# A change to a kernel

A Trainium2 kernel in raw Bass. Each change is traced through the code before it is run; then its result is given, and at the end why.

## The inputs

From the reference program:

~~~python
D_MODEL = 1024
BATCH = 1
SEQ = 256
DEPTH = 2
CHUNK = 64
Q_BLOCK = 128
NORM_EPS = 1e-6
DA_HEADS = 4
DA_DK = 64
DA_DV = 2 * DA_DK
HG_HEADS = 4
HG_DK = 128
HG_DV = 128
ML_HEADS = 4
ML_DK = 128
ML_DV = 128
ML_CONV = 4
N_BRANCH = 3
BRANCH_W = 512
D_FF = 2816
N_EXPERTS = 8
TOP_K = 2
N_DENSE = (DEPTH + 1) // 2
N_MOE = DEPTH // 2
A_QK = DA_HEADS * DA_DK
COLS = (('a_q1', A_QK), ('a_q2', A_QK), ('a_k1', A_QK), ('a_k2', A_QK),
        ('a_v', DA_HEADS * DA_DV),
        ('b_q', HG_HEADS * HG_DK), ('b_f', HG_HEADS * HG_DK),
        ('b_i', HG_HEADS * HG_DV), ('b_g', HG_HEADS * HG_DV),
        ('c_qk', 2 * ML_HEADS * ML_DK), ('c_v', ML_HEADS * ML_DV),
        ('c_o', ML_HEADS * ML_DV), ('c_i', ML_HEADS), ('c_f', ML_HEADS),
        ('gate', N_BRANCH * D_MODEL))
COL_NAMES = tuple(n for n, _ in COLS)
COL_OFFSETS = tuple(int(v) for v in np.cumsum([s for _, s in COLS])[:-1])
D_IN = sum(s for _, s in COLS)
HEAD_DIM = 64
BLOCK = 128
def setup_inputs(seed=0):
    out = dict(first_inputs(seed))
    for name, value in second_inputs(seed + 1).items():
        if name != "x":
            out[name + "_2"] = value
    return out
def setup_inputs(seed=0):
    import zlib
    import numpy as np
    out = dict(_drawn_inputs(seed))
    spreads = {}
    factors = {'norm1_w': 4.677,
     'norm2_w': 2.999,
     'c_conv_b': 6.889,
     'a_qnorm_w': 8.0,
     'a_knorm_w': 7.431,
     'a_lambda_q1': 4.753,
     'a_lambda_k1': 4.701,
     'a_lambda_q2': 5.926,
     'a_lambda_k2': 5.13,
     'a_subln_w': 8.0,
     'b_lb_logits': 3.675,
     'b_gnorm_w': 8.0,
     'c_igate_b': 64.0,
     'c_norm_w': 8.0,
     'moe_router_b': 6.972,
     'norm_g_2': 8.0,
     'fox_q_norm_2': 8.0,
     'fox_k_norm_2': 8.0,
     'dsw_q_norm_2': 8.0,
     'dsw_k_norm_2': 8.0}
    for name, (base, spread) in spreads.items():
        noise = np.random.default_rng([zlib.crc32(name.encode()), seed]).standard_normal(out[name].shape)
        drawn = base * np.exp(spread * noise) if base else spread * noise
        out[name] = __import__('jax').numpy.asarray(drawn.astype(out[name].dtype))
    for name, factor in factors.items():
        out[name] = (out[name] * factor).astype(out[name].dtype)
    return out
~~~

## The kernel

This version passes the check below. Parts that the changes do not touch are left out, as marked.

~~~python
import math
from contextlib import ExitStack, contextmanager
import numpy as np
import concourse.bass as bass
from concourse import mybir
F32 = mybir.dt.float32
I32 = mybir.dt.int32
ACT = mybir.ActivationFunctionType
ALU = mybir.AluOpType
X = mybir.AxisListType.X
P = 128
D = 1024
KC = D // P
T = 2
S = T * P
DEPTH = 2
UNIT = 2048
UC = UNIT // KC
RING = 11
RING_MIX = 7
RING_DSW = 6
WC = 2 * UC
KH = KC // 2
D_FF = 2816
FG = D_FF // UC
NE = 8
EXPERT_UNITS = 3 * FG
CAP = 96
# ... lines 29 to 37 left out
NEG = -1e30
HEADS = 4
# ... lines 40 to 45 left out
LEAD = (1, 4, 6)
# ... lines 47 to 56 left out
DSW_BLOCKS = ((0, 1), (3, 2))
DSW_WIDE = 4
SUMMED = ("act", "dve", "act", "act", "dve", "dve", "act")
# ... lines 60 to 65 left out
SHIFTED = ("n10", "n20", "n11", "n21")
# ... lines 67 to 69 left out
def dsw_units(q):
    first = summed_units(*DSW_BLOCKS[0]) if q else [(kh, b) for b in DSW_BLOCKS[0] for kh in range(2)]
# ... lines 72 to 90 left out
FFN_PARTS = [([(0, j) for j in range(20, 24)] + [(1, j) for j in range(24)])[(3 * g + 1) * (g > 0):3 * g + 4]
             for g in range(FG - 1)]
def stream_plan():
    def mixer(l):
        first = [("lead" if j in LEAD else "mod", l, j) for j in range(8)] if l == 0 else []
        pairs = [(name, l, j + o) for j in range(8) for name, o in (("b", 0), ("part", 8))[:2 - l]]
        parts = [("gate", 0, 8), ("branch", 0, 2)]
# ... lines 98 to 102 left out
    def ffn(name, e):
# ... lines 104 to 109 left out
    before = mixer(0) + ffn("f", 0) + mixer(1)
    experts = [u for e in range(NE) for u in ffn("m", e)]
    after = [("fox", 0, 4 * q + j) for q in range(QUADS) for j in FOX_ORDER] + [("foxo", 0, j) for j in range(4)]
    after += [("dsw", 0, 10 * q + j) for q in range(QUADS) for j in range(10)] + [("dswo", 0, j) for j in range(4)]
    return before, experts, after
def ring_plan():
    before, experts, after = stream_plan()
    experts = experts * (1 + len(PASSES))
    fills, last, out = [0] * RING, [None] * RING, []
    at, freed, order = 0, {"part": 0, "": 0}, list(range(RING_MIX))
    for name, l, j in before + experts + after:
        in_ffn = name[:2] in ("w1", "w2", "w3") or (name == "part" and (l == 1 or j >= 20))
        n = RING if in_ffn else RING_DSW if name[:3] == "dsw" else RING_MIX
        if out and n != kind:
            order, at = sorted(range(min(n, RING_MIX)), key=lambda s: last[s][0]), 0
# ... lines 125 to 135 left out
class Count:
    def __init__(self, sem):
        self.sem, self.n, self.turn = sem, 0, 0
    def more(self, n=1):
        self.n += n
        return self.sem, self.n + self.turn
    def at(self, n):
# ... lines 143 to 151 left out
            assert c.n - start[c] == n, (c.sem, c.n - start[c], n)
            c.turn, c.n = 0, start[c] + n * times
def two_blocks(nc, stream, cols_d, rows_d, bgate_d, x_d, pos_d, out_d, stop=None):
    n_before, n_experts, n_after = (len(u) for u in stream_plan())
# ... lines 156 to 161 stand in the diff
    parts_at = {p: n for n, p in enumerate(parts_order)}
    parts_by = {g: [(l, j // 4) for l, j in (FFN_PARTS[g - 2] if g >= 2 else []) if j % 4 == 3] for g in range(FG)}
    ctx = ExitStack()
    with ctx:
# ... lines 166 to 169 left out
        ring = sb("ring", P, RING, UNIT)
        W = ring[:, RING_MIX:RING, :].rearrange("p a b -> p (a b)")
        x = sb("x_rows", P, T, D)
        hT = sb("hT", P, KC, S)
        RW = 2560
        RA = sb("RA", P, T, RW)
        RB = sb("RB", P, T, RW)
        YT = sb("YT", P, 3, HEADS, S)
# ... lines 178 to 193 left out
        cond = sb("cond", P, KC)
# ... lines 195 to 227 left out
        ps = ctx.enter_context(nc.psum_tensor("ps", [P, 8, 512], F32))
        PART = [part_sum[:, :], QT2[:, 2048:3072]]
# ... lines 230 to 240 left out
        landed = [sem(f"landed{s}") for s in range(RING)]
        unit_done = sem("unit_done")
# ... lines 243 to 282 left out
        def bank_of(eng, key, turn=None):
            bank, s, v = full[key]
            eng.wait_ge(s, v if turn is None else turn * gain[s] + v)
            return bank
# ... lines 287 to 295 left out
        B_E, B_KP, B_B, B_Q, B_QP, B_K = (heads_T(a) for a in (0, 1024, 2048, 3072, 4096, 5632))
# ... lines 297 to 315 left out
        D_QT = [a.rearrange("p (v s) -> p v s", v=12) for a in (W[:, 0:3072], QT2[:, :])]
        OG = YT[:, :, :, :].rearrange("p b h s -> p (b h s)")[:, 0:T * D].rearrange("p (t d) -> p t d", t=T)
        S_TOP = part_sum[:, :].rearrange("p (i k s) -> p i k s", i=2, k=KH)
        S_LOW = YT[:, 2, :, :].rearrange("p h s -> p (h s)").rearrange("p (i k s) -> p i k s", i=2, k=KH)
# ... lines 320 to 327 stand in the diff
        def unit_k(s, k):
            return ring[:, s, k % KH * WC:(k % KH + 1) * WC]
        def unit_half(s, i):
            return by_k(ring[:, s, i * 2 * WC:(i + 1) * 2 * WC])
        gate_h = RA[:, 0, 0:1024].rearrange("p (n c) -> p n c", n=2)
        actT = RA[:, 1, 0:1024].rearrange("p (n k s) -> p n k s", n=2, k=2)
# ... lines 334 to 340 stand in the diff
        pick = flatY[:, 2 * D:2 * D + S].rearrange("p (t s) -> p t s", t=T)
        back = flatY[:, 2 * D + S:2 * D + 2 * S].rearrange("p (t s) -> p t s", t=T)
        pairs = [part_sum[:, 128 * i:128 * (i + 1)].rearrange("p (t i e) -> p t i e", t=T, i=NE) for i in range(2)]
        route = lambda o, n: small[:, o:o + T * n].rearrange("p (t e) -> p t e", t=T)
# ... lines 345 to 350 left out
        def _(pe):
# ... lines 352 to 354 left out
            from_dve, from_act = Count(dve_gave_pe), Count(act_gave_pe)
            freed = {}
            state = {"unit": 0, "U": 0, "T": 0, "S": 0}
            def free(bank):
                if bank in freed:
                    c, n = freed[bank]
                    pe.wait_ge(*c.at(n))
            def taken_by(who, banks, key, parts=1):
                c = took[who]
                for i in range(parts):
                    c.more()
                    ticket[key, i] = (who, c.n)
                for b in banks:
                    freed[b] = (c, c.n)
                ticket[key] = (who, c.n)
            def need(key):
                who, n = ticket[key]
                pe.wait_ge(*took[who].at(n))
# ... lines 373 to 380 left out
            def landed_unit(turn=None, base_fill=None):
                u = state["unit"]
                state["unit"] += 1
                s, fill, _ = plan[u]
                if turn is None:
                    pe.wait_ge(landed[s], 16 * fill)
                else:
                    pe.wait_ge(landed[s], turn * (16 * 3) + 16 * fill)
                return s
            def skip_unit():
                state["unit"] += 1
            def rows_unit(who, key, turn=None, tiles=T, lhs=None):
# ... lines 393 to 399 left out
                m.then_inc(unit_done, 1)
# ... lines 401 to 410 left out
            def columns_unit(who, key):
                s = landed_unit()
                b = next_bank("U")
                for c in range(2):
                    m = columns(s, b, c, 0, T)
                m.then_inc(unit_done, 1)
                unit_full(who, [b], key)
# ... lines 418 to 434 left out
            def lead_units(tag, units, by_columns=False, order=(0, 1)):
# ... lines 436 to 440 left out
                at = [(landed_unit(), next_bank("U")) for _ in units]
                for t in order:
                    if t == order[1]:
                        norm_turn(tag, t)
                    for i, ((s, b), (who, key)) in enumerate(zip(at, units)):
# ... lines 446 to 450 left out
                        if t == order[1]:
                            m.then_inc(unit_done, 1)
                            unit_full(who, [b], key)
            def unit_full(who, banks, key):
                done.more()
                full[key] = (banks[0], unit_done, done.n)
                taken_by(who, banks, key)
            def finish(m, who, banks, key, parts=1, later=False):
                c, sem_ = (for_dve, burst_for_dve) if who == "dve" else (for_act, burst_for_act)
                for m_ in m if isinstance(m, list) else [m]:
                    c.more()
                    m_.then_inc(sem_, 1)
                full[key] = (banks[0], sem_, c.n)
                if not later:
                    taken_by(who, banks, key, parts)
# ... lines 466 to 470 left out
            def norm_turn(tag, t):
                pe.wait_ge(*from_dve.more())
                ticket[tag, "rows", t] = from_dve.n
                for g in range(2):
                    transposes("act" if g and tag in SHIFTED else "dve", (tag, t, g),
                               [RB[:, t, (4 * g + i) * P:(4 * g + i + 1) * P] for i in range(4)],
                               parts=4 if tag in SHIFTED else 1)
            def mod_spread(l, part):
                pe.wait_ge(part_done, len(LEAD) + 4 * parts_at[l, part] + 4)
                acc = PART[parts_at[l, part] % 2]
                if part in (2, 5):
                    for i in range(2):
                        b = next_bank("T")
                        m = pe.matmul(ps[:, b, :], ones[:, :], acc[:, 512 * i:512 * (i + 1)],
                                      start=True, stop=True)
                        finish(m, "dve", [b], ("modp", l, part, i))
                else:
                    b = next_bank("T")
                    for i in range(8):
                        ms = [pe.matmul(ps[o:o + 64, b, i:i + 1], acc[:, i * P + o:i * P + o + 64], ones[:, 0:1],
                                        start=True, stop=True) for o in (0, 64)]
                    finish(ms, "dve", [b], ("modp", l, part, 0))
# ... lines 493 to 499 left out
            def mod(l, units):
                for j in units:
# ... lines 502 to 511 left out
                    m.then_inc(unit_done, 1)
                    unit_full("dve", [b], ("mod", l, j))
            def diff_attention(l):
# ... lines 515 to 551 left out
                else:
# ... lines 553 to 557 left out
                    m.then_inc(unit_done, 1)
# ... lines 559 to 579 left out
            def hgrn(l):
                Qb, Kb, Qp, Kp, att, attx = B_Q, B_K, B_QP, B_KP, B_ATT, B_ATTX
                columns_unit("act", ("c", l, 0))
                for n in range(len(LEVELS) + 1):
# ... lines 584 to 596 left out
                    for i, (t, h) in enumerate(ATT):
                        at = {1: [(h % 2, 0, 1)], 2: [(j, j, j + 1) for j in (0, 2)]}.get(
# ... lines 599 to 633 left out
            def mlstm(l):
# ... lines 635 to 637 left out
                pe.wait_ge(*from_act.more())
# ... lines 639 to 650 left out
                pe.wait_ge(*from_act.more())
# ... lines 652 to 657 left out
                for h in range(HEADS):
# ... lines 659 to 661 left out
                    if h % 2:
                        m.then_inc(unit_done, 1)
# ... lines 664 to 672 left out
            def merge(l, br):
                need(("yT", l, br, T - 1))
                for j in range(2):
# ... lines 676 to 681 left out
                    m.then_inc(unit_done, 1)
                    unit_full("dve", [b, b + 1], ("branch", l, br, j))
            def project(tag, src_ready, then=None):
# ... lines 685 to 689 left out
                at = []
                for t in range(T):
                    need((tag, t, 1))
                    for j in range(4):
# ... lines 694 to 704 left out
                        if t:
                            m.then_inc(unit_done, 1)
# ... lines 707 to 763 left out
            def back_to_tokens():
                for n in range(2):
                    pe.wait_ge(*from_dve.more())
                    for t in range(T):
                        b = (6, 0)[t] + n
                        free(b)
                        m = pe.matmul(ps[:, b, :], back[0:CAP, t, :], slot_rows[0:CAP, n * 512:(n + 1) * 512],
# ... lines 771 to 782 stand in the diff
                            for k in range(2):
                                m = pe.matmul(ps[:, 4 + 2 * t + n, :], actT[:, g % 2, k, t * P:(t + 1) * P],
                                              ring[:, s, k * D + n * 512:k * D + n * 512 + 512],
                                              start=g == 0 and k == 0, stop=g == FG - 1 and k == 1)
                    if only == [0]:
                        return m
                    m.then_inc(unit_done, 1)
                    done.more()
                    full["y", l, 1] = (4, unit_done, done.n)
                for g in range(FG):
# ... lines 793 to 810 stand in the diff
                        mod_spread(*part)
                    m = down(g, s1, [0])
                    for_dve.more()
                    m.then_inc(burst_for_dve, 1)
                    full["y", l, 0] = (4, burst_for_dve, for_dve.n)
                    taken_by("dve", [4, 5], ("y", l, 0))
# ... lines 817 to 820 left out
            def expert_unit(who, key, turn):
                s = landed_unit(turn)
                b = next_bank("U")
                for c in range(2):
                    for k in range(KC):
                        for j in range(2):
# ... lines 827 to 829 left out
                            if c and k == KC - 1:
                                m.then_inc(unit_done, 1)
# ... lines 832 to 835 left out
            def expert_down(l, g, turn):
# ... lines 837 to 850 left out
                for g_, s_ in kept:
                    for k in range(2):
                        for j in range(4):
                            m = pe.matmul(ps[32 * j:32 * (j + 1), 5, 0:256], actT_e[:, g_ % 3, k, WIDE:CAP],
                                          ring[:, s_, k * D + 256 * j:k * D + 256 * (j + 1)], **flags(g_, k))
                            if k and g_ == g:
                                m.then_inc(unit_done, 1)
# ... lines 858 to 875 left out
            def ffn(l):
# ... lines 877 to 939 left out
            sums = Count(sums_made)
            def summed_product(key, i):
# ... lines 942 to 946 left out
                s11, _, s22, s21 = (u[0] for u in units)
                b = next_bank("U")
                if i in (0, 1):
                    s, fill, _ = units[0 if i == 0 else 3]
                    pe.wait_ge(landed[s], 16 * fill)
                in_place = key[0] != "dsw"
                if i in ((2, 3, 6) if in_place else (2, 4, 6)):
                    pe.wait_ge(*sums.more())
                left = {0: lambda k: hT[:, k, 0:P], 1: lambda k: hT[:, KH + k, 0:P], 6: lambda k: hT[:, KH + k, P:S]}
                side = {2: 1, 3: 0, 4: 2, 5: 3}
# ... lines 957 to 967 left out
                if i in (UNIT_ENDS_IN_PLACE if in_place else UNIT_ENDS):
                    m.then_inc(unit_done, 1)
# ... lines 970 to 972 left out
            def wide_half(key, t, kh, last):
# ... lines 974 to 982 left out
                if last:
                    m.then_inc(unit_done, 1)
# ... lines 985 to 990 left out
            def attention(groups, tag, name, steps, qk, val, turn, then=None):
# ... lines 992 to 1027 left out
                def half(qd, j, t):
# ... lines 1029 to 1033 left out
                    if t == T - 1:
                        m.then_inc(unit_done, 1)
# ... lines 1036 to 1048 left out
                def out_part(t, halves_, ks):
                    while len(at) < 4:
                        at.append(landed_unit())
                    for i in halves_:
                        b = i if t else 5 + 2 * i
                        for k in ks:
# ... lines 1055 to 1059 left out
                            if t == 0 and k == 3:
                                m.then_inc(unit_done, 1)
# ... lines 1062 to 1066 left out
                        else:
                            m.then_inc(unit_done, 1)
# ... lines 1069 to 1226 left out
        def _(sp):
# ... lines 1228 to 1254 left out
            def expert_loads(base):
                with sp.Fori(0, NE - 1) as i:
                    for k in range(EXPERT_UNITS):
                        s = plan[base + RING + k][0]
                        sp.wait_ge(unit_done, i * EXPERT_INCS + plan[base + RING + k][2][2])
                        sp.dma_start(ring[:, s, :],
                                     stream[bass.ds(i * EXPERT_UNITS + (n_before + RING + k), 1), :, :]
                                     .squeeze(0)).then_inc(landed[s], 16)
                for k in range((NE - 1) * EXPERT_UNITS + RING, n_experts):
                    load(base + k, n_before + k)
            if units > n_before:
# ... lines 1266 to 1273 left out
                with sp.Else():
                    for s in range(RING):
                        sp.sem_inc(landed[s], 16 * (extra // RING))
# ... lines 1277 to 1287 left out
            def link(ins):
                n[0] += 1
                ins.then_inc(pool_step, 1)
                pool.wait_ge(pool_step, n[0])
# ... lines 1292 to 1370 left out
        def _(act):
# ... lines 1372 to 1374 left out
            def link(ins, c=step):
                ins.then_inc(c.sem, 1)
                act.wait_ge(*c.more())
            def fn(out, in_, func, **kw):
                return nc.scalar.activation(out, in_, func, **kw)
            def taken(key):
                who, n = ticket[key]
                act.wait_ge({"dve": dve_took, "act": act_took}[who], n)
            def rows_out(key, dst, func=ACT.Copy, turn=None):
                b = bank_of(act, key, turn)
                tiles = dst.shape[1]
                link(fn(dst, ps[:, b, 0:tiles * UC].rearrange("p (t c) -> p t c", t=tiles), func), took)
# ... lines 1387 to 1422 left out
            def angles():
                act.wait_ge(*from_dve.more())
                link(fn(sinr[:, :, :], sinr[:, :, :], ACT.Sin))
                link(fn(cosr[:, :, :], cosr[:, :, :], ACT.Sin), gave_dve)
            def diff_attention(l):
# ... lines 1428 to 1436 left out
                for n, (t, h) in enumerate(ATT):
# ... lines 1438 to 1445 left out
                    dst = ((B_B, B_Q)[n // 2][:, 2 * (n % 2):2 * (n % 2) + 2, :] if n < 4
# ... lines 1447 to 1524 left out
            def mixer(l):
# ... lines 1526 to 1557 left out
                    store_rows(1)
                norm_out(f"n2{l}", 1, A2_l[l], modc_l[l][:, 24:32])
                if l == 1:
                    link(fn(junk_a[:, 0:1], eps[:, 0:1], ACT.Exp))
            def store_rows(t):
# ... lines 1563 to 1571 stand in the diff
                norm_out("n11", 0, A1_l[1], modc_l[1][:, 0:8])
                norm_sum(1)
            def expert(l, turn=None):
                for g in range(FG):
                    b = bank_of(act, ("w1", l, g), turn)
                    link(fn(gate_e[:, g % 2, :, :], ps[:, b, 0:2 * CAP].rearrange("p (k s) -> p k s", k=2), ACT.Silu),
# ... lines 1578 to 1584 left out
            def ffn(l):
# ... lines 1586 to 1629 left out
            def gate_silu(qd):
                a = (RA, RB)[qd % 2][:, :, 9 * UC:10 * UC]
                fn(a, a, ACT.Silu).then_inc(gate_made, 1)
            def attention(groups, tag, name, steps, turned):
# ... lines 1634 to 1644 left out
                def exps(qd, n):
                    t, _ = heads_at(qd)[n]
# ... lines 1647 to 1747 left out
        def _(dve):
            step, took = Count(dve_step), Count(dve_took)
            gave_pe, gave_act = Count(dve_gave_pe), Count(dve_gave_act)
            from_act = Count(act_gave_dve)
            part = Count(part_done)
            v = nc.vector
            def link(ins, c=step):
                ins.then_inc(c.sem, 1)
                dve.wait_ge(*c.more())
            def taken(key, turn=None):
                _, n = ticket[key]
                dve.wait_ge(act_took, n if turn is None else turn * gain[act_took] + n)
            def tt(out, a, b, op, c=step):
                link(v.tensor_tensor(out, a, b, op), c)
            def ts(out, a, s1, s2, op0, op1=None, c=step):
                if op1 is None:
                    link(v.tensor_scalar(out, a, s1, None, op0), c)
                else:
                    link(v.tensor_scalar(out, a, s1, s2, op0, op1), c)
            def stt(out, a, s_, b, op0, op1, c=step):
                link(v.scalar_tensor_tensor(out, a, s_, b, op0, op1), c)
            def view(b, n, w=P):
                return ps[:, b, 0:n * w].rearrange("p (n s) -> p n s", n=n)
            def mean_for_root(a, n):
                ts(a, a, 1.0 / n, EPS, ALU.mult, ALU.add, c=gave_act)
            def root_inverted(a):
                dve.wait_ge(*from_act.more())
# ... lines 1775 to 1794 left out
            def constants():
# ... lines 1796 to 1802 left out
                dve.wait_ge(*from_act.more())
# ... lines 1804 to 1809 left out
                dve.wait_ge(*from_act.more())
# ... lines 1811 to 1813 left out
            def angles():
                for g, r in enumerate(DILATIONS):
                    link(v.tensor_scalar(idx2[:, :], idx[:, :], r - 1, None, ALU.bitwise_and))
                    ts(dmask[:, g, :], idx2[:, :], 0.0, NEG, ALU.is_gt, ALU.mult)
                    tt(dmask[:, g, :], dmask[:, g, :], causal[:, :], ALU.add)
                tt(dmask[:, 0, 0:P], dmask[:, 0, 0:P], causalT[:, :], ALU.add)
                link(v.memset(qc66[:, :], 1.0))
                ts(qc66[0:64, 0:1], col("foxq")[0:64, :], 0.125, None, ALU.mult)
                link(v.tensor_copy(qc66[0:64, 1:2], col("foxk")[0:64, :]))
                inv = (np.float32(500000.0) ** (-np.arange(0, 16, 2, dtype=np.float32) / np.float32(16)))
                posf, turns_ = small[:, 16:18], cosr[:, :, :]
                link(v.tensor_copy(posf, posi[:, :]))
                for j in range(ROT):
                    ts(sinr[:, :, j:j + 1], posf.unsqueeze(2), float(inv[j]), None, ALU.mult)
                two_pi = 2 * math.pi
                c1 = 6.28125
                c2 = float(np.float32(int((two_pi - c1) * 2 ** 20) / 2 ** 20))
                c3 = two_pi - c1 - c2
                ts(turns_, sinr[:, :, :], 1 / two_pi, None, ALU.mult)
                ts(turns_, turns_, 12582912.0, None, ALU.add)
                ts(turns_, turns_, -12582912.0, None, ALU.add)
                for c_ in (c1, c2, c3):
                    stt(sinr[:, :, :], turns_, -c_, sinr[:, :, :], ALU.mult, ALU.add)
                ts(cosr[:, :, :], sinr[:, :, :], math.pi / 2, None, ALU.add)
                w = small[:, 20:36].rearrange("p (t j) -> p t j", t=T)
                ts(w, cosr[:, :, :], math.pi, -two_pi, ALU.is_gt, ALU.mult)
                tt(cosr[:, :, :], cosr[:, :, :], w, ALU.add)
                ts(cosr[:, :, :], cosr[:, :, :], 3.1415925, -3.1415925, ALU.min, ALU.max)
                ts(sinr[:, :, :], sinr[:, :, :], 3.1415925, -3.1415925, ALU.min, ALU.max, c=gave_act)
            def mod(l, units):
# ... lines 1844 to 1861 left out
            def lead_part(i):
                row_product(lead_at[LEAD[i]], LEADS[:, i, :])
            def mod_part(l, j):
                n = parts_at[l, j // 4]
# ... lines 1866 to 1872 stand in the diff
                for k in range(KC):
                    w = ring[:, s, k * UC:(k + 1) * UC]
                    if k == 0:
                        ts(acc, w, cond[:, 0:1], None, ALU.mult)
                    else:
                        stt(acc, w, cond[:, k:k + 1], acc, ALU.mult, ALU.add, c=part if k == KC - 1 else step)
            def mod_spread(l, p):
                if p in (2, 5):
                    dve.wait_ge(bgate_in, 16 * DEPTH)
                    for i in range(2):
                        b = bank_of(dve, ("modp", l, p, i))
                        g = gates_l[l][:, p // 3, 512 * i:512 * (i + 1)]
                        tt(g, ps[:, b, :], g, ALU.add, c=took)
                else:
                    b = bank_of(dve, ("modp", l, p, 0))
                    link(v.tensor_copy(modc_l[l][:, 8 * p:8 * p + 8], ps[:, b, 0:8]), took)
# ... lines 1889 to 1913 left out
            def added(key, i, a, first):
                at = bank_of(dve, (key, i))
                taken((key, first))
                tt(a, ps[:, at, :], a, ALU.add, c=took)
            def diff_attention(l):
# ... lines 1919 to 1962 left out
                def weights(n):
                    nk = (ATT[n][0] + 1) * P
                    i, E = 2 * (n % 2), A_E[n % 2]
                    dve.wait_ge(*from_act.more())
# ... lines 1967 to 2002 left out
            def forgets(l):
                link(v.memset(B_ATT, 0.0))
                dve.wait_ge(*from_act.more())
# ... lines 2006 to 2014 left out
            def hgrn(l):
                if l > 0:
                    dve.wait_ge(*from_act.more())
# ... lines 2018 to 2037 left out
                for i, m in enumerate(LEVELS):
                    dve.wait_ge(*from_act.more())
# ... lines 2040 to 2065 left out
                dve.wait_ge(*from_act.more())
# ... lines 2067 to 2075 left out
            def mlstm(l):
# ... lines 2077 to 2092 left out
                dve.wait_ge(*from_act.more())
# ... lines 2094 to 2125 left out
                for h in range(HEADS):
                    dve.wait_ge(*from_act.more())
# ... lines 2128 to 2135 left out
            def merge(l, br):
                tmp = W[:, 0:1024].rearrange("p (t c) -> p t c", t=T)
                if br in (0, 2):
                    dve.wait_ge(*from_act.more())
                for j in range(2):
# ... lines 2141 to 2143 left out
                    dst = out if br == 0 else tmp
# ... lines 2145 to 2184 left out
            def mixer(l):
                if l == 0:
                    dve.wait_ge(cols_in, 16)
                    dve.wait_ge(*from_act.more())
# ... lines 2189 to 2211 left out
                merge(l, 1)
                merge(l, 2)
                v.memset(junk[:, 0:1], 0.0).then_inc(work_free, 1)
                if l == 0:
# ... lines 2216 to 2234 stand in the diff
                        picks(pos_all, w_all, e + 1)
                    if e == 0 and g == 1:
                        pair_rows_known()
                    if (turn is not None or (e is not None and e < NE - 1)) and g == 3:
                        token_of_slots(l, turn)
                    if turn is not None and g == FG - 3:
                        turn_tokens(token_rows_in[l - 1], turn * 16 + 16)
                    if e is not None and e < NE - 1 and g == FG - 3:
                        turn_tokens(token_rows_in[0], 16 * (e + 1))
                    if e == NE - 1:
                        if g == 1:
                            for t in range(T):
                                ts(back[0:CAP, t, :], iotaf[0:CAP, :], slot_token[0:CAP, t:t + 1], None, ALU.is_equal)
                        if g in (FG - 2, FG - 1):
                            i = g - FG + 2
# ... lines 2250 to 2260 stand in the diff
                    ts(pick[:, t, :], iotaf[:, :], pos[:, t, e:e + 1], None, ALU.is_equal,
                       c=gave_pe if t else step)
            def token_of_slots(l, turn):
                b = bank_of(dve, ("tok", l), turn)
# ... lines 2265 to 2268 left out
                v.memset(junk[:, 0:1], 0.0).then_inc(token_known[0 if turn is None else l - 1], 1)
# ... lines 2270 to 2274 left out
            def turn_tokens(landed_, n):
# ... lines 2276 to 2281 left out
                dve.wait_ge(*step.at(step.n))
# ... lines 2283 to 2296 left out
            def experts(l):
# ... lines 2298 to 2304 left out
                with turns(dve, NE, {c: gain[c.sem] for c in (took, step, gave_pe, gave_act)}) as i:
# ... lines 2306 to 2317 left out
            def main_experts():
# ... lines 2319 to 2331 left out
                for t in range(T):
                    at = bank_of(dve, ("back", t))
# ... lines 2334 to 2336 left out
            def pair_rows_known():
# ... lines 2338 to 2341 left out
                at = route(416, NE)
# ... lines 2343 to 2354 left out
                for i in range(2):
                    is_it = route(432, NE)
                    ts(is_it, cnt, float(i), None, ALU.is_equal)
                    tt(is_it, is_it, chosen, ALU.mult)
                    tt(is_it, is_it, at, ALU.mult)
                    link(v.tensor_reduce(mx, is_it, X, ALU.add))
                    link(v.tensor_copy(pair_row[:, i, :], mx))
# ... lines 2362 to 2368 stand in the diff
                        y = ps[:, 4 + 2 * t:6 + 2 * t, :].rearrange("p a b -> p (a b)")
                        tt(RB[:, t, 0:D], y, gates_l[0][:, 1, :], ALU.mult, c=took)
                        tt(x[:, t, :], x[:, t, :], RB[:, t, 0:D], ALU.add, c=gave_act)
                        norm_rows(t)
# ... lines 2373 to 2390 left out
                dve.wait_ge(*from_act.more())
# ... lines 2392 to 2419 left out
            sums = Count(sums_made)
            def token_sums(place):
                a11, a12, a21, a22 = (hT[:, KH * k:KH * (k + 1), t * P:(t + 1) * P] for t in range(T) for k in range(2))
                s = S_OF[place]
                tt(s[0], a21, a22, ALU.add)
                tt(s[1], s[0], a11, ALU.subtract)
                tt(s[2], a11, a21, ALU.subtract)
                tt(s[3], a12, s[1], ALU.subtract)
            def first_sums_in_place(key):
                units = ticket["units", key]
                for s, fill, _ in units[0:3]:
                    dve.wait_ge(landed[s], 16 * fill)
# ... lines 2432 to 2436 left out
            def next_sum_in_place(key):
                s11, _, s22 = (u[0] for u in ticket["units", key][0:3])
# ... lines 2439 to 2441 left out
            def first_sum(key, before):
                units = ticket["units", key]
                for s, fill, _ in units[0:2]:
                    dve.wait_ge(landed[s], 16 * fill)
# ... lines 2446 to 2449 left out
            def next_sums(key):
                (s12, _, _), (s22, fill, _) = ticket["units", key][1:3]
                dve.wait_ge(landed[s22], 16 * fill)
# ... lines 2453 to 2456 left out
            def last_sum(key, t2=D_T2):
                s, fill, _ = ticket["units", key][3]
                dve.wait_ge(landed[s], 16 * fill)
# ... lines 2460 to 2462 left out
            def summed_in(qd, g, i):
                key = ("dsw", qd, g)
                ha, hb = DSW_BLOCKS[g]
                t, b, first = {1: (0, ha, 0), 4: (1, hb, 3), 5: (0, hb, 2)}[i]
                at = bank_of(dve, (key, i))
# ... lines 2468 to 2530 left out
            def fox():
# ... lines 2532 to 2587 left out
                dve.wait_ge(*from_act.more())
# ... lines 2589 to 2594 left out
            def dsw():
# ... lines 2596 to 2621 left out
                def items(qd, n):
                    first, second = ("dsw", qd, 0), ("dsw", qd, 1)
# ... lines 2624 to 2646 left out
                dve.wait_ge(unit_done, spare_free)
# ... lines 2648 to 2671 left out
def unit_of(w, c0, n=UC):
    k = w.shape[0] // P
    return w[:, c0:c0 + n].reshape(k, P, n).transpose(1, 0, 2).reshape(P, k * n)
def columns(a):
    return np.asarray(a).reshape(-1, P).T
def lay_out(inp):
    before, experts, after = stream_plan()
    units = before + experts + after
    stream = np.empty((len(units), P, UNIT), np.float32)
    w_in, w_branch, w_out, w_mod = inp["w_in"], inp["w_branch"], inp["w_out"], inp["w_mod"]
    starts = {n: [c for lo, hi in spans for c in range(lo, hi, UC)]
              for n, spans in (("a", W_IN_A), ("b", W_IN_B), ("c", W_IN_C))}
# ... lines 2684 to 2690 stand in the diff
            stream[u] = unit_of(w_in[l][kh * KH * P:(kh + 1) * KH * P], b * WC, WC)
        elif name in starts:
            stream[u] = unit_of(w_in[l], starts[name][j])
        elif name == "gate" and l == SET_LAYER and j >= 8:
            kh, b = summed_units(0, 1)[j - 8]
# ... lines 2696 to 2710 left out
        elif name == "dsw":
            kh, b = dsw_units(j // 10)[j % 10]
# ... lines 2713 to 2729 left out
        for name, key in (("aq", "a_qnorm_w"), ("ak", "a_knorm_w")):
            put(name, np.concatenate([inp[key][l]] * 2)[:, None], l)
        for name, key in (("subln", "a_subln_w"), ("gnorm", "b_gnorm_w"), ("cnorm", "c_norm_w"),
                          ("ib", "c_igate_b"), ("fb", "c_fgate_b")):
# ... lines 2734 to 2761 left out
~~~

## The check

Each version is built for the chip and then run in the instruction-level simulator with its race detector on. The run must end, and the outputs must be finite and agree with the reference within bounds. A version can fail by a data race, a semaphore race, a deadlock, NaN or inf, wrong values, a read of memory that it has not written, or a refusal by the build. The simulator fills memory that was never written with NaN and refuses most reads of bytes that still belong to an earlier tile. The race detector takes semaphore waits and drains, with what follows from them, as order. Queue order serves between TensorE's matmuls and transposes, except in the row-tile case below; on another engine it does not order a compute instruction's write after an earlier compute instruction's read, whatever the distance. It also counts as data races, when nothing orders them, two engines on one PSUM bank and 32-partition quadrant, reads included; two matmuls from different row tiles of one tiling mode into one bank and quadrant; and two Pool instructions in which different Q7 cores both read or both write the same 16 partitions, the cores being counted from each operand's start partition. A wait on an engine's compute instruction covers its earlier compute instructions. Most reads of SBUF or PSUM bytes last written under another tensor's name are refused, padding included.

## Change 1, to the kernel above

~~~diff
--- before.py
+++ after.py
@@ -156,6 +156,7 @@
     plan, spare_free = ring_plan()
     names = stream_plan()[0]
     part_units = {(l, j): u for u, (name, l, j) in enumerate(names) if name == "part"}
+    ffn_at = {(name[:2], g): u for u, (name, _, g) in enumerate(names) if name in ("w1f", "w3f")}
     lead_at = {j: u for u, (name, l, j) in enumerate(names) if name == "lead"}
     n_parts = len(part_units) + len(LEAD)
     parts_order = list(dict.fromkeys((l, j // 4) for l, j in part_units))
@@ -320,8 +321,18 @@
         S_MIX = QT2[:, 2048:3072].rearrange("p (i k s) -> p i k s", i=2, k=KH)
         S_OF = {"dsw": [S_TOP[:, 0], S_TOP[:, 1], S_LOW[:, 0], S_LOW[:, 1]],
                 "mix": [S_TOP[:, 0], S_TOP[:, 1], S_MIX[:, 0], S_MIX[:, 1]]}
+        flatY = YT[:, :, :, :].rearrange("p b h s -> p (b h s)")
+        def by_f(a):
+            return a.rearrange("p (k c) -> p k c", k=KH)
+        def block_of(s, kh, c):
+            return ring[:, s, kh * KH * UC:(kh + 1) * KH * UC].rearrange("p (k c) -> p k c", k=KH)[:, :, c * P:(c + 1) * P]
         def by_k(a):
             return a.rearrange("p (k c) -> p k c", c=WC)
+        S_FFN = flatY[:, 0:2048].rearrange("p (i k s) -> p i k s", i=4, k=KH)
+        S_OF["ffn"] = [S_FFN[:, i] for i in range(4)]
+        F_UP = flatY[:, 2048:3072].rearrange("p (n c) -> p n c", n=2)
+        F_T = {name: [by_f(R[:, i // 2, 1024 + i % 2 * WC:1024 + (i % 2 + 1) * WC]) for i in range(4)]
+               for name, R in (("w1", RA), ("w3", RB))}
         D_T1 = [by_k(ring[:, RING_DSW, i * 2 * WC:(i + 1) * 2 * WC]) for i in range(2)]
         D_T2 = [by_k(gates_row[:, 1, :]), by_k(early[:, 0:2 * WC])]
         M_T2 = [by_k(gates_row[:, i, :]) for i in range(2)]
@@ -334,7 +345,6 @@
         pair_rows = [[RB[:, t, 1024 * i:1024 * (i + 1)] for t in range(T)] for i in range(2)]
         gate_e = RA[:, 0, 1024:1024 + 4 * CAP].rearrange("p (n k s) -> p n k s", n=2, k=2)
         actT_e = RA[:, 1, 1024:1024 + 6 * CAP].rearrange("p (n k s) -> p n k s", n=3, k=2)
-        flatY = YT[:, :, :, :].rearrange("p b h s -> p (b h s)")
         slot_rows = flatY[:, 0:D]
         token_rows = flatY[:, D:2 * D]
         turned = RA[:, 0, 1536:1536 + KC * CAP].rearrange("p (k s) -> p k s", k=KC)
@@ -771,12 +781,28 @@
                                       start=True, stop=True)
                         if n:
                             finish(m, "dve", [b - 1, b], ("back", t))
+            def column_product(key, s, b0, i):
+                b = b0 + (i in (1, 3, 5))
+                free(b)
+                if i == 2:
+                    pe.wait_ge(*sums.more())
+                w = {0: block_of(s, 0, 0), 1: block_of(s, 1, 0), 2: F_T[key[0]][1], 3: F_T[key[0]][2],
+                     4: F_T[key[0]][0], 5: block_of(s, 1, 1), 6: F_T[key[0]][3]}[i]
+                side = {2: 1, 3: 0, 4: 2, 5: 3}
+                for k in range(KH):
+                    rhs = (S_OF["ffn"][side[i]][:, k, :] if i in side else
+                           hT[:, k + KH * (i > 0), (i == 6) * P:(i == 6) * P + P])
+                    m = pe.matmul(ps[:, b, 0:P], w[:, k, :], rhs, start=k == 0 and i in (0, 1, 3),
+                                  stop=k == KH - 1, skip_group_check=i not in (0, 1, 3))
+                if i == 5:
+                    m.then_inc(unit_done, 1)
+                    unit_full(SUMMED[i], [b], (key, i))
+                else:
+                    finish(m, SUMMED[i], [b], (key, i))
             def swiglu(l):
-                def down(g, s=None, only=None):
-                    if s is None:
-                        s = landed_unit()
+                def down(g, s, only):
                     need(("w3", l, g))
-                    for t in range(T) if only is None else only:
+                    for t in only:
                         for n in range(2):
                             if g == 0:
                                 free(4 + 2 * t + n)
@@ -793,18 +819,21 @@
                     if g == 0:
                         lead_units(f"n2{l}", [("act", ("w1", l, 0)), ("dve", ("w3", l, 0))], True)
                         continue
-                    columns_unit("act", ("w1", l, g))
-                    columns_unit("dve", ("w3", l, g))
-                    if g < FG - 1:
-                        down(g - 1)
-                        for _ in FFN_PARTS[g - 1]:
-                            skip_unit()
-                        for part in parts_by[g]:
-                            mod_spread(*part)
-                        continue
+                    at = [(name, landed_unit()) for name in ("w1", "w3")]
+                    for i in range(len(SUMMED)):
+                        for n, (name, s) in enumerate(at):
+                            column_product((name, l, g), s, 2 * n, i)
+                    taken_by("act", [], ("w1", l, g))
+                    taken_by("dve", [], ("w3", l, g))
                     s0 = landed_unit()
                     for _ in FFN_PARTS[g - 1]:
                         skip_unit()
+                    if g < FG - 1:
+                        down(g - 1, s0, [0])
+                        for part in parts_by[g]:
+                            mod_spread(*part)
+                        down(g - 1, s0, [1])
+                        continue
                     s1 = landed_unit()
                     down(g - 1, s0, [0])
                     for part in parts_by[g]:
@@ -1563,9 +1592,15 @@
                 act.wait_ge(dve_gave_pe, ticket["n21", "rows", t])
                 act.dma_start(tokens_d[t * P:(t + 1) * P, :], RB[:, t, 0:D]).then_inc(rows_stored, 16)
             def swiglu(l):
-                for g in range(FG):
-                    rows_out(("w1", l, g), gate_h[:, g % 2, :].rearrange("p (t c) -> p t c", t=T), ACT.Silu)
-                    if g == 1:
+                rows_out(("w1", l, 0), gate_h[:, 0, :].rearrange("p (t c) -> p t c", t=T), ACT.Silu)
+                for g in range(1, FG):
+                    for i, t, c in ((0, 0, 0), (2, 0, 1), (3, 1, 1), (6, 1, 0)):
+                        for name, dst in (("w1", gate_h), ("w3", F_UP)):
+                            b = bank_of(act, ((name, l, g), i))
+                            link(fn(dst[:, g % 2, c * S + t * P:c * S + (t + 1) * P], ps[:, b, 0:P], ACT.Copy), took)
+                    taken((("w1", l, g), 5))
+                    link(fn(gate_h[:, g % 2, :], gate_h[:, g % 2, :], ACT.Silu), took)
+                    if g == 2:
                         angles()
                 root_table()
                 norm_sum(0)
@@ -1866,7 +1901,15 @@
                 if j % 4 == 0 and n >= 2:
                     of = parts_order[n - 2]
                     bank_of(dve, ("modp", *of, int(of[1] in (2, 5))))
-                row_product(part_units[l, j], PART[n % 2][:, (j % 4) * UC:(j % 4 + 1) * UC])
+                s, fill, _ = plan[part_units[l, j]]
+                dve.wait_ge(landed[s], 16 * fill)
+                for i in range(2):
+                    k = j % 4 * 2 + i
+                    w = ring[:, s, i * D:(i + 1) * D]
+                    if k == 0:
+                        ts(PART[n % 2], w, cond[:, 0:1], None, ALU.mult)
+                    else:
+                        stt(PART[n % 2], w, cond[:, k:k + 1], PART[n % 2], ALU.mult, ALU.add, c=part if i else step)
             def row_product(u, acc):
                 s, fill, _ = plan[u]
                 dve.wait_ge(landed[s], 16 * fill)
@@ -2216,19 +2259,59 @@
                     mod_spread(0, 4)
                 mod_bias(l, 24, A2_l[l], "n2")
                 project(f"m{l}o", f"n2{l}", A2_l[l], modc_l[l][:, 24:32], gates_l[l][:, 0, :])
-            def hidden(l, turn=None, dense=False, e=None):
+            def swiglu(l):
+                def added(name, g, i, t, c, first):
+                    key = (name, l, g)
+                    b = bank_of(dve, (key, i))
+                    taken((key, first))
+                    a = (gate_h if name == "w1" else F_UP)[:, g % 2, c * S + t * P:c * S + (t + 1) * P]
+                    tt(a, ps[:, b, 0:P], a, ALU.add, c=took)
+                def column_sums(name, g):
+                    s, fill, _ = plan[ffn_at[name, g]]
+                    dve.wait_ge(landed[s], 16 * fill)
+                    if g > 1:
+                        bank_of(dve, ((name, l, g - 1), 6))
+                    t3, t2, t1, t4 = F_T[name]
+                    tt(t3, block_of(s, 1, 1), block_of(s, 0, 1), ALU.subtract)
+                    tt(t2, t3, block_of(s, 0, 0), ALU.add)
+                    tt(t1, block_of(s, 1, 1), t2, ALU.subtract)
+                    tt(t4, block_of(s, 1, 0), t2, ALU.subtract, c=sums)
+                def hidden_of(g):
+                    taken(("w1", l, g))
+                    up = view(bank_of(dve, ("w3", l, g)), 2, S) if g == 0 else F_UP[:, g % 2, :].rearrange("p (k s) -> p k s", k=2)
+                    tt(actT[:, g % 2, :, :], up, gate_h[:, g % 2, :].rearrange("p (k s) -> p k s", k=2), ALU.mult, c=took)
+                taken((f"n2{l}", 1, 1))
+                token_sums("ffn")
+                for name in ("w1", "w3"):
+                    column_sums(name, 1)
+                hidden_of(0)
+                for g in range(1, FG):
+                    parts = FFN_PARTS[g - 1]
+                    for name in ("w1", "w3"):
+                        added(name, g, 1, 0, 0, 0)
+                    if g > 1:
+                        for p in parts[:1]:
+                            mod_part(*p)
+                    for i, t, c, first in ((4, 1, 1, 3), (5, 0, 1, 2)):
+                        for name in ("w1", "w3"):
+                            added(name, g, i, t, c, first)
+                    if g < FG - 1:
+                        for name in ("w1", "w3"):
+                            column_sums(name, g + 1)
+                    if g == 3:
+                        dve.wait_ge(*from_act.more())
+                    hidden_of(g)
+                    for p in parts_by[g]:
+                        mod_spread(*p)
+                    if g == 1:
+                        angles()
+                    for p in parts[int(g > 1):]:
+                        mod_part(*p)
+            def hidden(l, turn=None, e=None):
                 for g in range(FG):
                     taken(("w1", l, g), turn)
                     b = bank_of(dve, ("w3", l, g), turn)
-                    if dense:
-                        tt(actT[:, g % 2, :, :], view(b, 2, S), gate_h[:, g % 2, :].rearrange("p (k s) -> p k s", k=2),
-                           ALU.mult, c=took)
-                    else:
-                        tt(actT_e[:, g % 3, :, :], view(b, 2, CAP), gate_e[:, g % 2, :, :], ALU.mult, c=took)
-                    if dense and g == 0:
-                        angles()
-                    if dense and g == 1:
-                        dve.wait_ge(*from_act.more())
+                    tt(actT_e[:, g % 3, :, :], view(b, 2, CAP), gate_e[:, g % 2, :, :], ALU.mult, c=took)
                     if turn is not None and g == 0:
                         picks(pos9, w9, 1)
                     if e is not None and e < NE - 1 and g == 0:
@@ -2250,11 +2333,6 @@
                             for t in range(T):
                                 dve.wait_ge(pair_in[2 * i + t], 16)
                                 tt(x[:, t, :], x[:, t, :], pair_rows[i][t], ALU.add)
-                    if dense and g >= 1:
-                        for p in FFN_PARTS[g - 1]:
-                            mod_part(*p)
-                        for p in parts_by[g]:
-                            mod_spread(*p)
             def picks(pos, w, e):
                 link(v.tensor_copy(tokw[:, :, 1:2], w[:, :, e:e + 1]))
                 for t in range(T):
@@ -2362,7 +2440,7 @@
                 v.memset(junk[:, 0:1], 0.0).then_inc(pairs_known, 1)
             def ffn(l):
                 if l == 0:
-                    hidden(l, dense=True)
+                    swiglu(l)
                     mod_bias(1, 0, A1_l[1], "n1")
                     for t in range(T):
                         bank_of(dve, ("y", l, t))
@@ -2684,7 +2762,9 @@
     ffns = {"f": [inp[n] for n in ("ffn_w1", "ffn_w3", "ffn_w2")],
             "m": [inp[n][0] for n in ("moe_w1", "moe_w3", "moe_w2")]}
     for u, (name, l, j) in enumerate(units):
-        if name in ("mod", "part", "lead"):
+        if name == "part":
+            stream[u] = unit_of(w_mod[l][j % 4 * 2 * P:(j % 4 + 1) * 2 * P], j // 4 * D, D)
+        elif name in ("mod", "lead"):
             stream[u] = unit_of(w_mod[l], j * UC)
         elif name == "a" and l == SET_LAYER and j >= 2:
             kh, b = summed_units(1, 2)[j - 2]
~~~

### Trace

1. The diff, hunk by hunk.
 - `ffn_at`: a map from (w1/w3, g) to stream unit.
 - Views: `S_FFN` is flatY 0:2048 and `F_UP` is flatY 2048:3072. `F_T` is RA and RB columns 1024:2048 of both rows. `block_of` is a 4x128 block of a ring slot. `flatY` moves up.
 - PE: `column_product` is new (banks 0/1 for w1, 2/3 for w3), and `down` loses its defaults. For g >= 1 the loop issues seven products per weight, then `taken_by("act", [], ("w1", l, g))` and `taken_by("dve", [], ("w3", l, g))`.
 - ACT `swiglu`: four copies per weight, then a Silu waiting on `taken((("w1", l, g), 5))`. `angles` moves to g == 2.
 - DVE `mod_part`: two 1024-wide steps per unit.
 - DVE `swiglu`: replaces the dense path of `hidden`.
 - `lay_out`: "part" units hold two 128-row chunks by 1024 columns.

2. Are the views in bounds? flatY has 3*4*256 = 3072 columns, and `F_UP` ends at 3072. The `F_T` slices are 1024:1536 and 1536:2048 of RW = 2560. They miss `gate_h` (RA row 0, 0:1024), `actT` (RA row 1, 0:1024) and the norm rows (RB, 0:1024). This closes.

3. Is the algebra right? Let b11, b12, b21, b22 be `block_of(s, kh, c)`. `column_sums` gives t3 = b22-b12, t2 = b22-b12+b11, t1 = b22-t2 = b12-b11 and t4 = b21-t2. `token_sums` gives S1 = a21+a22, S2 = S1-a11, S3 = a11-a21 and S4 = a12-S2.
 Bank b0 holds a11b11 (i=0), then adds S2*t2 (i=2), S3*t3 (i=4) and a22*t4 (i=6). Bank b0+1 holds a12b21 (i=1), is restarted with S1*t1 (i=3), then adds S4*b22 (i=5).
 The copies and adds form C11 = P0+P1, C12 = U(i=2)+bank(i=5), C22 = U(i=4)+P(i=3) and C21 = bank(i=6). That is the Winograd form. The destination `c * S + t * P` matches the (k s) view. `start` is set only for i in (0, 1, 3), so later products find their bits set and accumulate, as the Trainium skill's PSUM page describes for matmuls without first_mm. The values close.

4. `mod_part`: the unit is now rows j%4*2*128 onward, 256 of them, and columns j//4*D onward. The code uses `k = j % 4 * 2 + i` with `ring[:, s, i * D:(i + 1) * D]`, so j%4 = 3 gives k = 6, 7. The first ts occurs at k = 0. The increment is `c=part if i else step`, once per unit, so PE's wait of `len(LEAD) + 4 * parts_at + 4` keeps its meaning. This closes.

5. Sums and slot release: per g, DVE makes two `sums` increments, w1 then w3, and PE takes `sums.more()` at i == 2 in the same order. `unit_done` is raised at i = 5, after the last read of the slot by PE. The column sums of that slot were waited for at i = 2. Product i = 6 reads only `F_T[3]` and hT. Overwriting F_T for g+1 waits on `bank_of(dve, ((name, l, g - 1), 6))`, where g-1 is the group whose sums are being replaced. This closes.

6. Order of took counts: for g = 1, let A be PE's act count and V its dve count before the group. PE's `SUMMED` order gives act tickets:
 - w1 i=0: A+1; w3 i=0: A+2
 - i=2: A+3, A+4
 - i=3: A+5, A+6
 - i=6: A+7, A+8
 - the closing `taken_by`: A+9

 ACT issues copies 0, 2, 3, 6 for w1 and w3, then Silu, nine in all. The dve tickets are i=1: V+1, V+2; i=4: V+3, V+4; i=5: V+5, V+6; closing V+7. DVE issues the same. The counts match.

7. Do the ticket keys stay distinct? `finish` calls `taken_by(who, banks, (key, i))` with key = ("w1", 0, 1), so product 0 stores `ticket[(("w1", 0, 1), 0)] = ("act", A+1)`. But `taken_by` also contains
 `for i in range(parts): c.more(); ticket[key, i] = (who, c.n)`
 with parts = 1. The closing `taken_by("act", [], ("w1", l, g))` therefore executes `ticket[("w1", 0, 1), 0] = ("act", A+9)`. In Python `ticket[key, 0]` has the key (("w1", 0, 1), 0), the same tuple as product 0's key. The entry A+1 is replaced by A+9. Likewise `ticket[(("w3", 0, 1), 0)]` becomes ("dve", V+7).

8. Who reads that entry? The PE function stands first and fills `ticket`; the DVE function stands last and reads the final dictionary. Its first add is `added("w1", 1, 1, 0, 0, 0)`, which does `taken((("w1", 0, 1), 0))`, that is `dve.wait_ge(act_took, n)` with n = A+9. That is the Silu of g = 1, not the first copy.
 Could ACT reach A+9? The copies are A+1..A+8, and before the Silu stands `taken((("w1", l, g), 5))`. Entry 5 is not overwritten, so it is dve_took >= V+5. DVE's V+1 is the very add that waits. So DVE waits for Silu and Silu waits for DVE.

9. Does anything else let it through? PE's product i = 3 writes bank 1, whose `free(b)` waits for dve_took to cover i = 1's ticket, V+1. It is held too. ACT then reaches at most A+4 (i = 0 and 2 for both weights) and stops at `bank_of` for i = 3. No other ACT took increment stands between these in `swiglu`, so act_took cannot reach A+9. The cycle is fixed by constants and does not depend on schedule.

10. Is an earlier failure visible? Before g = 1, `token_sums` waits `taken(("n20", 1, 1))`, the ACT half of the transposes; DVE shifts its own half. The sums overwrite YT after the merge products, which precede the n2 transposes on PE. `hidden_of(0)` waits for both products. The first `column_sums` waits for the landed slots, and its writes to RA/RB 1024:2048 follow the same PE and ACT waits. `full` is not touched by `taken_by`, so `bank_of` finds its entries. The body of `stream_plan.ffn` is left out, so the exact names "w1f" and "w3f" cannot be confirmed, though `name[:2] in ("w1", "w2", "w3")` and the "f" argument agree with them. No earlier race appears.

11. Had the w1 wait passed, the w3 add would wait act_took against a number from the dve count, which is also wrong, but it comes after the stop. The g >= 2 groups have the same collision and are never reached.

12. Weighing: algebra, layouts, slot release and counts hold. The one certain fault is the key collision between `ticket[key, i]` and the product key `(key, 0)`. It makes the first add of g = 1 wait for a Silu that itself waits for that group's adds. The forecast is a deadlock in the dense FFN of layer 0 at g = 1, with PE, ACT and DVE all held.

Verdict before the run: it deadlocks (chance of passing: 3 in 100).

### Result

The version deadlocked.

~~~text
DeadlockException: Deadlock detected!
simulate(): machine quiescent with 42 timeline(s) still parked — deadlock:
  core 0 I-1569: parked on SemWait { wait: SyncWait { sync_type: semaphore, id: 114, ant_name: Some("dve_took"), wait_mode: sem_ge_imm, wait_value: Some(83), wait_reg: None }, receive_overhead_ns: 29 }
  core 0 I-15874: parked on SemWait { wait: SyncWait { sync_type: semaphore, id: 111, ant_name: Some("unit_done"), wait_mode: sem_ge_imm, wait_value: Some(52), wait_reg: None }, receive_overhead_ns: 0 }
  core 0 I-17653: parked on SemWait { wait: SyncWait { sync_type: semaphore, id: 125, ant_name: Some("rows_stored"), wait_mode: sem_ge_imm, wait_value: Some(32), wait_reg: None }, receive_overhead_ns: 8 }
[cut]
~~~

## Trying a fix

Steps 7 and 8 name this fault: the overwritten product-0 ticket. The `dve_took` wait for 83 is likely a PE or ACT wait held by it; `unit_done` 52 and `rows_stored` 32 are likely downstream. The message is cut, so `act_took` stays unseen.

~~~diff
--- before.py
+++ after.py
@@ -824,6 +824,7 @@
                         for n, (name, s) in enumerate(at):
                             column_product((name, l, g), s, 2 * n, i)
-                    taken_by("act", [], ("w1", l, g))
-                    taken_by("dve", [], ("w3", l, g))
+                    for who, name in (("act", "w1"), ("dve", "w3")):
+                        took[who].more()
+                        ticket[name, l, g] = (who, took[who].n)
                     s0 = landed_unit()
                     for _ in FFN_PARTS[g - 1]:
~~~

The closing entries still count one take each, for Silu and for `hidden_of`, but no longer write `ticket[key, 0]`, so the adds after product 0 wait for the copies again, in w1 and w3 alike. Counts and bank owners stay as they were. The groups from g = 1 on then run for the first time; buffer reuse and the left-out bank choice of `mod_spread` are the remaining risks, and the printed waits seem to cover them. Chance of passing: 82 in 100.

The patched version passed the check.

The pass confirms that the restored tickets end the deadlock in the simulator; the patched version was not run on a chip. It cures the fault: the wrong waits go, no wait is added and no part of the change is given up. The forecast's "The groups from g = 1 on then run for the first time" is not quite true: by step 9, copies 0 and 2 of g = 1 had already been reached. No printed line shows another place to mend.

## Why change 1 failed

When a ticket is read, it must name the take that it was stored for, or a later one that follows it and can happen without the reader (for DVE's `taken`, one of the same engine), because the count in it is a constant fixed then. That follows from `ticket[key, i] = (who, c.n)`. Before the change each weight of a group from g = 1 on had one registration, through `columns_unit`, so no product entry existed to be replaced. Waits that cannot be met are a cause of hangs by the Trainium skill's page on debugging hangs, so a chip would hang too (not run).

The trace in hindsight. Step 7 decided the verdict by finding the shared tuple, and steps 8 and 9 closed the cycle; all three hold. Step 11's w3 fault is real, and the patched version removes it as well, because the w3 product entry is no longer replaced and keeps A+2. Step 10 rests partly on left-out lines (the merge reads of YT, the names built in `stream_plan`). The pass of the patched version settles those doubts for the simulator, along with the algebra, the layout and the F_T reuse of steps 3 to 5.

To carry over. When a change registers sub-tickets as `(key, i)` through a helper that itself writes `ticket[key, i]`, list the tuples of both levels. Check that no later registration replaces an entry that is still to be read, by a later-traced engine or by `need` in the same function, with a take that waits for the reader or with a take of another engine.
